# Transformer block with two attention branches and a 32-expert mixture-of-experts layer

A Trainium2 kernel in Tile, and a series of changes to it. Each change is traced through the code, then its result is given.

The kernel normalizes and modulates 256 tokens, runs an MLA and a GLA branch, and then routes each token to its experts. In the expert loop the PE gathers up to 64 tokens per expert through a selection matrix `G`, multiplies them by gate, up and down weights, and adds the result into four PSUM accumulators through `S`. A conditional block handles up to 32 further tokens of an expert, and `crowded()` handles any beyond those. Weights arrive in tiles of 16 KiB per partition through `Ring`, which issues a new load when `done` frees a place; most temporaries come from pool `mo`, with one slot per tag unless `bufs` says otherwise. Tile's semaphores and slot releases order the engines, and from partway through expert 0 on `tc.manual_schedule(engines={E.PE})` keeps the PE in the order of the code.

## The inputs

The reference program's inputs, by name, type and shape:

~~~text
x: float32 [1, 256, 1024]
c: float32 [1, 1024]
ctx: float32 [1, 256, 1024]
c_ctx: float32 [1024]
w_mod: float32 [1, 1024, 6144]
b_mod: float32 [1, 6144]
g_pre_mix: float32 [1, 1024]
g_post_mix: float32 [1, 1024]
g_pre_ffn: float32 [1, 1024]
g_post_ffn: float32 [1, 1024]
w_in: float32 [1, 1024, 4032]
gla_w_a2_f: float32 [1, 16, 256]
gla_b_a_f: float32 [1, 256]
gla_w_a2_b: float32 [1, 16, 256]
gla_b_a_b: float32 [1, 256]
gla_g_norm: float32 [1, 128]
mla_g_q: float32 [1, 256]
mla_w_uq: float32 [1, 256, 768]
mla_g_kv: float32 [1, 128]
mla_w_uk: float32 [1, 128, 512]
mla_w_uv: float32 [1, 128, 512]
w_br_gla: float32 [1, 512, 1024]
w_br_mla: float32 [1, 512, 1024]
w_out: float32 [1, 1024, 1024]
router_w: float32 [1, 1024, 32]
router_b: float32 [1, 32]
w_gate: float32 [1, 32, 1024, 1024]
b_gate: float32 [1, 32, 1024]
w_up: float32 [1, 32, 1024, 1024]
b_up: float32 [1, 32, 1024]
w_down: float32 [1, 32, 1024, 1024]
b_down: float32 [1, 32, 1024]
~~~

## The kernel

This version passes the check below. Parts that the changes do not touch are left out, as marked.

~~~python
from contextlib import ExitStack
import concourse.bass as bass
import concourse.tile as tile
from concourse import mybir
from concourse.bass import ds, ts
from concourse._compat import with_exitstack
F32 = mybir.dt.float32
F32R = mybir.dt.float32r
BF16 = mybir.dt.bfloat16
I32 = mybir.dt.int32
U32 = mybir.dt.uint32
AF = mybir.ActivationFunctionType
ALU = mybir.AluOpType
PSUM = bass.MemoryType.PSUM
D = 1024
EPS = 1e-6
NE = 32
SLOTS = 64
MORE = 32
EB = 2
EARLY = 10
LIMIT = 7.0
ALPHA = 1.702
PLAN = ("a0:0 p0:1 a1:2 a2:0 a3:2 p1:0 f0:1 f1:2 p2:1 f2:2 p3:0 f3:2 g0:2 p4:1 g1:2 g2:2 p5:0 g3:2 p6:1 p7:0 "
        "wo0:2 w_br_mla:1 w_br_gla:0 wo1:1")
RING_E = "a0 e0 a1 a2 c0 d0"
_CST = [("ident", 128), ("iota", 96), ("sel", 32), ("sel2", 2), ("nhalf", 8), ("bounds", 6), ("sid", 2)]
_TAB = [("rope", 128), ("tabq", 512), ("tabk", 512), ("cumf", 128), ("cumb", 128), ("revf", 128), ("revb", 128),
        ("revfc", 128), ("revbc", 128), ("ones", 128)]
_PC = [("gpre", 8), ("bsh", 8), ("bsc", 8), ("gpref", 8), ("bshf", 8), ("bscf", 8), ("gq", 2), ("gkv", 1),
       ("gnorm", 1)]
def _cols(table):
    at, n = {}, 0
    for name, w in table:
        at[name] = (n, w)
        n += w
    return at, n
CST, CST_N = _cols(_CST)
TAB, TAB_N = _cols(_TAB)
PC, PC_N = _cols(_PC)
TAB_1 = TAB["cumf"][0]
class Ring:
    def __init__(self, nc, sources, follow=None):
        self.nc, self.sources, self.follow = nc, sources, follow
        self.pools, self.slots = [], 0
        self.loaded, self.issued, self.taken, self.freed = {}, 0, 0, 0
        self.order, self.last = [], None
    def add(self, pool, tag, bufs, times=1):
        self.order += [(pool, tag, bufs)] * times
        self.slots = len(self.order)
    def pump(self, most=None):
        last = min(len(self.sources), self.freed + self.slots, self.issued + (most or len(self.sources)))
        while self.issued < last:
# ... lines 54 to 56 left out
            t = pool.tile([128, 4096], F32, tag=tag, bufs=bufs, name=f"w{i}")
# ... lines 58 to 64 left out
            self.issued += 1
    def take(self):
        v = self.loaded.pop(self.taken)
        self.taken += 1
        return v
    def done(self, n=1):
        self.freed += n
        self.pump()
class Slots:
    def __init__(self, nc, pool, plan):
        self.nc, self.pool, self.plan = nc, pool, list(plan)
        self.views, self.slot, self.last = {}, {}, {}
        self.busy = set()
    def pump(self, most=None):
        left = []
        waiting = set(self.busy)
        for name, tag, shape, src in self.plan:
            if tag in waiting or most == 0:
                waiting.add(tag)
                left.append((name, tag, shape, src))
# ... lines 85 to 89 left out
            t = self.pool.tile([128, 4096], F32, tag=tag, name=name)
            v = t.rearrange("p (a b) -> p a b", a=shape[0])
            for part, at in src if isinstance(src, list) else [(src, slice(None))]:
                self.last[name] = self.nc.sync.dma_start(v[at], part)
            self.views[name], self.slot[name] = v, tag
        self.plan = left
    def take(self, name):
        return self.views.pop(name)
    def done(self, name):
        self.busy.discard(self.slot[name])
        self.pump()
@with_exitstack
def block_kernel(ctx: ExitStack, tc: tile.TileContext, a, out):
    nc = tc.nc
    def pool(name, **kw):
        cm = tc.tile_pool(name=name, bufs=1, **kw)
        return cm, cm.__enter__()
    def close(cm):
        cm.__exit__(None, None, None)
    const = ctx.enter_context(tc.tile_pool(name="const", bufs=1))
    ring_z = ctx.enter_context(tc.tile_pool(name="ring_z", bufs=1))
    ring_a = ctx.enter_context(tc.tile_pool(name="ring_a", bufs=1))
    ring_b = ctx.enter_context(tc.tile_pool(name="ring_b", bufs=1))
    def rows_of(w):
        return ((4, 1024), w)
    def mod_src(r):
        for c in range(4):
            if r == 0:
                yield ((16, 256), [])
            else:
                yield ((2, 2048), a["w_mod_" + "fg"[r - 1]][c])
# ... lines 121 to 128 left out
    for n in ("w_br_mla", "w_br_gla"):
        loads[n] = rows_of(a[n])
    for c in range(2):
        loads[f"wo{c}"] = rows_of(a["w_out"][c])
    plan = [tuple(x.split(":")) for x in PLAN.split()]
    ring = Slots(nc, ring_a, [(n, "wa" + t, *loads[n]) for n, t in plan])
    def follow(ins, prev):
        if prev is not None:
            tc.add_manual_dep(ins.ins, prev.ins.name,
                              mybir.DependencyInfo(mybir.DependencyClass.NoSync, mybir.DependencyReason.DATA),
                              reason="in the order of use")
    src = []
    for e in range(NE):
        for n in ("w_gate", "w_up", "w_down"):
            for c in range(2):
                if e == NE - 1 and n == "w_down":
                    w = a["w_down_last"][c]
                    src.append(((8, 512), [(w[:, ts(q, 2)], ts(q, 2)) for q in range(4)]))
                elif e == NE - 1 and n == "w_up":
                    shape, w = rows_of(a[n][e, c])
                    src.append((shape, [(w[:, ds(q, 1)], ds(q, 1)) for q in range(4)]))
                else:
                    src.append(rows_of(a[n][e, c]))
    moe = Ring(nc, src, follow)
    def ahead(pool, tag, dma):
        moe.add(pool, tag, 1)
        moe.last = dma
        moe.pump(1)
    pc = const.tile([128, PC_N], F32, name="pc")
    cst = const.tile([128, CST_N], F32, name="cst")
    def P(name):
        o, w = PC[name]
        return pc[:, o:o + w]
    def mm(o, l, r, start, stop):
        nc.tensor.matmul(o, l, r, start=start, stop=stop)
    def mm3(o, l, r, start, stop):
        mm(o, l[0], r[0], start, False)
        mm(o, l[0], r[1], False, False)
        mm(o, l[1], r[0], False, stop)
    def rstd(dst, ss, n):
        nc.vector.tensor_scalar(dst, ss, 1.0 / n, EPS, op0=ALU.mult, op1=ALU.add)
        nc.gpsimd.tensor_tensor(dst, dst, C("nhalf")[:, :dst.shape[1]], op=ALU.pow)
    ps_cm, ps = pool("ps", space=PSUM, side="right")
    psz_cm, psz = pool("psz", space=PSUM)
    def zbank(name, shape=(128, 512)):
        return psz.tile(list(shape), F32, tag="z", bufs=4, name=name)
    def bank(name, shape=(128, 512)):
        return ps.tile(list(shape), F32, tag="b", bufs=3, name=name)
    def mbank(name, shape=(128, 512)):
        return ps.tile(list(shape), F32, tag="m", bufs=1, name=name)
    ws_cm, wsp = pool("ws")
    pre_cm, pre = pool("pre")
    def C(name):
        if name in CST:
            o, w = CST[name]
            return cst[:, o:o + w]
        o, w = TAB[name]
        return tab[:, o:o + w]
    def ptile(name, shape, dt=F32):
        return pre.tile(shape, dt, tag=name, name=name)
    places = [ring_b.tile([128, 4096], F32, tag=f"wb{k}", name=f"place{k}") for k in range(3)]
    def place(k, at, n, *shape):
        t = places[k][:, at:at + n]
        return t.rearrange("p (a b) -> p a b", a=shape[0]) if shape else t
    tab = place(0, 0, TAB_N)
    za = place(0, 2048, 512)
# ... lines 195 to 204 left out
    la_c, la = (pre.tile([128, 2, 512], F32, tag=n, name="la" + n) for n in ("ogh", "ogl"))
    hx_cm, hxp = pool("hx", side="right")
    x_cm, xp = pool("xp", side="right")
    hs = [[p.tile([128, 8, 256], F32R, tag=f"h{i}" + t, name=f"h{i}" + t) for t in "hl"] for i, p in enumerate((hxp, pre))]
    cc = hxp.tile([128, 8, 2], F32, name="cc")
    xt = [xp.tile([128, D], F32, tag=f"x{s}", name=f"x{s}") for s in range(4)]
    nc.scalar.dma_start(cc, a["cc"])
    E = mybir.EngineType
# ... lines 213 to 221 left out
    def load_a(*ks):
        for k in ks:
            if k % 2 == 0:
                wa[k // 2] = ring.take(f"a{k // 2}")
            nc.sync.dma_start(wa[k // 2][:, ts(k % 2, 8)], a["w_mod_a"][k])
    def load_p0(k, n):
        nc.sync.dma_start(w0[:, ds(k, n)], a["w_in"][0][:, ds(k, n)])
# ... lines 229 to 235 left out
    cz = hxp.tile([128, 8, 32], F32, name="cz")
    zb = xp.tile([128, 512], BF16, name="zb")
    nc.vector.memset(zb, 0.0)
    nc.vector.memset(cz, 0.0)
    csig = hxp.tile([128, 8, 2], F32, name="csig")
    nc.scalar.activation(csig, cc, AF.Sigmoid)
    nc.vector.tensor_mul(cz[:, :, 0:2], cc, csig)
    one = const.tile([128, 32], F32, name="one")
    nc.vector.memset(one, 1.0)
    sums = ring_z.tile([128, 4096], F32, tag="wz0", name="sums")
    low = sums[:, 2048:].rearrange("p (i s n) -> p i s n", i=2, s=2)
    sums = dict(f=sums[:, :2048], g=sums[:, 2048:])
    def mod_part(name, jj, done=True):
        c, acc, first = int(name[1]), sums[name[0]], name[1] == "0" and jj == 0
        if jj == 0:
# ... lines 251 to 263 left out
    def mod_sum(g, pm):
        for n in range(4):
            mm(pm[32 * n:32 * n + 32], one, sums[g][:, ts(n, 512)], True, True)
    def mod_cols(pm, ms, streams, bsh, bsc, gain, mk):
# ... lines 268 to 275 left out
        A = const.tile([128, streams, 8], F32, name="mA_" + gain)
        B = const.tile([128, streams, 8], F32, name="mB_" + gain)
        def v(t):
            return t.rearrange("p s (h a) -> p s h a", h=2)
        def wide(n):
            return P(n).rearrange("p (h a) -> p h a", h=2).unsqueeze(1).to_broadcast([128, streams, 2, 4])
# ... lines 282 to 285 left out
    def split(src, p, tag, bufs=2, w=1024, eng=None):
# ... lines 287 to 290 left out
        hi, lo = (p.tile([128, w], F32R, tag=tag + t, bufs=bufs, name=tag + t)[:, :n] for t in "hl")
# ... lines 292 to 298 left out
    def warm0(n):
        for _ in range(n):
            mm(pw, zb[:, :128], zb, True, True)
    warm0(12)
    ss = xp.tile([128, 4], F32, name="ss")
    rs = xp.tile([128, 4], F32, name="rs")
# ... lines 305 to 309 left out
    def xnT(i, j, n):
        t = gv.rearrange("p a (b c) -> p (a b) c", b=2)[:, j:] if i == 0 else \
            (zk if j >= 4 else dna.rearrange("p (a b) -> p a b", a=4))[:, j % 4:]
        return t[:, :n]
    rows = const.tile([128, 512], F32, name="rows")
    nc.gpsimd.memset(rows, 0.0)
    rw = const.tile([128, 8, 32], F32, name="rw")
    rb = const.tile([128, 32], F32, name="rb")
    mA = const.tile([128, 2, 8], F32, name="mA_gpre")
    mB = const.tile([128, 2, 8], F32, name="mB_gpre")
# ... lines 320 to 329 left out
    def mods_turned(k):
        pt = mbank(f"pt{k}", (128, 2, 2))
        for b in range(2):
            mm(pt[:, b], ms[k][:, ts(b, 128)], C("sel2"), True, True)
        nc.vector.tensor_scalar(mA[:, :, k], pt[:, 1], P("bsc")[:, k:k + 1], 1.0, op0=ALU.add, op1=ALU.add)
        nc.vector.tensor_scalar(mB[:, :, k], pt[:, 0], P("bsh")[:, k:k + 1], None, op0=ALU.add)
        nc.vector.tensor_scalar(mA[:, :, k], mA[:, :, k], P("gpre")[:, k:k + 1], None, op0=ALU.mult)
    def modulated(k):
        t = hxp.tile([128, 2, 256], F32, tag="h32", bufs=2, name=f"h32_{k}")
        for i in range(2):
            x32 = xnT(i, k, 1)[:, 0]
            A, B = (m[:, i, k:k + 1] for m in (mA, mB))
# ... lines 342 to 359 left out
    def weights(k):
        if k % 2 == 0:
            parts[k // 2] = [wsp.tile([128, 2, 512], F32R, tag="ws" + t, bufs=2, name="ws" + t) for t in "hl"]
# ... lines 363 to 413 left out
    def load_uq(pr):
        wuqs[pr] = mla.tile([128, 2, 256], F32, tag="wuq", bufs=2, name=f"wuq{pr}")
        nc.sync.dma_start(wuqs[pr], a["w_uq"][pr])
    wuv = mla.tile([128, 512], F32, tag="pe", bufs=3, name="wuv")
# ... lines 418 to 428 left out
    zr = mla.tile([128, 512], F32, tag="pe", bufs=3, name="zr")
# ... lines 430 to 433 left out
    def flat(p):
        return p.rearrange("p a b -> p (a b)")
    def token_norm(i, r, n):
        nc.vector.tensor_scalar(rd[:, r], p_sums[i][:, r], 1.0 / n, EPS, op0=ALU.mult, op1=ALU.add)
        nc.gpsimd.tensor_tensor(rd[:, r], rd[:, r], C("nhalf")[:, r], op=ALU.pow)
# ... lines 439 to 451 left out
    def uq(pr, mk=bank):
# ... lines 453 to 460 left out
        q = qs[pr] = mla.tile([128, 2, 256], F32, tag="q", bufs=2, name=f"q{pr}")
# ... lines 462 to 470 left out
    def over_rows(p, s0, n):
        for s in range(n):
            mm(p[:, ts(s, 128)], rd[:, s0 + s:s0 + s + 1].to_broadcast([128, 128]), C("ident"), True, True)
    def log_decays():
        for l in (la_c, la):
            nc.scalar.activation(l, l, AF.Ln, bias=1.0)
        for i, l in enumerate((la_c, la)):
            nc.vector.tensor_sub(l, low[:, i], l)
# ... lines 479 to 485 left out
    def z_cols(w, c, outs):
        for _ in cols_steps(w, c, outs):
            pass
# ... lines 489 to 500 left out
    def work():
# ... lines 502 to 508 left out
        def keys():
            ring.done("p1")
            nc.scalar.copy(zk[:, 0:2], pk[0].rearrange("p (a b) -> p a b", a=2))
            nc.vector.tensor_copy(zk[:, 2:4], pk[1].rearrange("p (a b) -> p a b", a=2))
# ... lines 513 to 519 left out
        for n in range(6):
# ... lines 521 to 525 left out
            for c in range(0, 4, 2):
                p = zbank("p_gate", (128, 2, 256))
                def gate(n=n, p=p, to=dst[:, c:c + 2], c=c):
                    if n:
                        nc.scalar.activation(to, p, AF.Sigmoid)
# ... lines 531 to 540 left out
    def prep():
        nonlocal ahead_
        if ahead_ is None:
            ahead_ = next(source, None)
            if ahead_:
                next(ahead_[0])
# ... lines 547 to 577 left out
    def decay(l, i, s):
        p = bank(f"p_la{i}{s}")
        mm(p, za[:, ts((2 + s if i == 0 else s), 128)], a2, True, True)
        nc.scalar.activation(l[:, s], p, AF.Abs)
        nc.vector.tensor_scalar(low[:, i, s], p, 0.0, None, op0=ALU.min)
# ... lines 583 to 601 left out
    def transposed(u):
        pr, i, t = u // 4, u // 2 % 2, u % 2
        pe = unit.pop(u)
        if t == 0:
            probs[pr, i] = mla.tile([128, 4, 2, 128], F32, tag="pT", bufs=3, name=f"pT{pr}{i}")
# ... lines 607 to 617 left out
        def store():
            nc.scalar.copy(om[0][:, pr], p[:, :256])
            nc.vector.tensor_sub(om[1][:, pr], p[:, :256], om[0][:, pr].bitcast(F32))
        later.append(store)
    MODS = {0: "f0", 2: "f1", 6: "f2", 10: "f3", 14: "g0"}
    mods = []
    def flush():
        for f in later:
            f()
        later.clear()
    def turned_keys():
        p = bank("p_zkT", (128, 2, 256))
        for k in range(2):
            for s in range(2):
                nc.tensor.transpose(p[:, k, ts(s, 128)], zk[:, s, ts(k, 128)], C("ident"))
        later.append(lambda: nc.vector.tensor_copy(zkT, p))
    def f_mods():
        pm = mbank("pm_f")
        mod_sum("f", pm)
        m = mod_cols(pm, hxp.tile([128, 512], F32, tag="h32", bufs=2, name="ms2"), 1, "bshf", "bscf", "gpref", bank)
# ... lines 638 to 643 left out
    for u in range(16):
# ... lines 645 to 647 left out
        mx = mla.tile([128, 4], F32, tag="mx", bufs=4, name="mx")
# ... lines 649 to 654 left out
        pe = unit[u] = mla.tile([128, 512], F32, tag="pe", bufs=3, name="pe")
# ... lines 656 to 695 left out
    zm = [pre.tile([128, 8, 256], F32, tag="h1" + t, name="zm" + t) for t in "hl"]
    gla_cm, gla = pool("gla", reuse_waits="tile")
    ltb = const.tile([128, 128], BF16, name="ltb")
    oneb = const.tile([128, 128], BF16, name="oneb")
    RB = const.tile([128, 2, D], BF16, name="RB")
    sel = const.tile([128, 32], BF16, name="selb")
    kx = [place(2, 1536 + 1024 * t, 512, 2) for t in range(2)]
    qx = [t.rearrange("p (a b c) -> p a b c", a=2, b=2) for t in
          (place(2, 3584, 512), gla.tile([128, 512], F32, tag="qx1", name="qx1"))]
# ... lines 705 to 730 left out
    st = gla.tile([128, 4, 2, 2, 128], F32, name="st")
    ke = [gla.tile([128, 2, 256], F32, tag=f"ke{s}", name=f"kec{s}") for s in range(2)]
    for s in range(2):
# ... lines 734 to 740 left out
        er = gla.tile([128, 2, 256], F32, tag="er", bufs=2, name=f"erc{s}")
        nc.scalar.activation(er, p, AF.Exp)
        nc.vector.tensor_mul(ke[s], er, zk[:, 2 + s:3 + s].to_broadcast([128, 2, 256]))
    Q(1)
    def ds_mm(p, k, s, d, first, last):
        for pr in range(2):
            for i in range(2):
                hd = 2 * pr + i
                mm(p[64 * i:64 * i + 64, d, pr], k[:, d, 64 * hd:64 * hd + 64],
                   gv[:, s, ts(hd, 128)], first is None or first and pr == 0, first is None or last and pr == 1)
    p = bank("p_sc", (128, 2, 2, 128))
    for s in range(2):
        for d in range(2):
            ds_mm(p, ke[s], 2 + s, d, s == 0 and d == 0, s == 1 and d == 1)
    def ends(p=p):
        nc.vector.tensor_copy(st[:, 0, 0], p[:, 0])
        nc.vector.tensor_copy(st[:, 3, 1], p[:, 1])
    later.append(ends)
    def decays(t):
# ... lines 760 to 764 left out
        e1 = gla.tile([128, 2, 2, 128], F32, tag="e1", bufs=2, name=f"e1_{t}")
        e2 = gla.tile([128, 2, 2, 128], F32, tag="e2", bufs=2, name=f"e2_{t}")
# ... lines 767 to 771 left out
        er = gla.tile([128, 2, 256], F32, tag="er", bufs=2, name=f"er{t}")
# ... lines 773 to 800 left out
    def queries(t):
        for d in range(2):
            for i in range(2):
                r = slice(64 * i, 64 * i + 64)
                nc.vector.tensor_mul(qx[d][r, :, i], zq[r, :, ts(t, 128)], ee[t][0][r, d])
# ... lines 806 to 816 left out
    def scores(t, d):
        if d == 0:
            pos[t] = bank(f"po{t}", (128, 4, 128))
        for pr in range(2):
            p = bank(f"p_at{t}{d}{pr}", (128, 2, 128))
            mm(p, ee[t][1][:, d, pr], qx[d][:, pr].rearrange("p a b -> p (a b)"), True, True)
            at = ats[pr] = gla.tile([128, 2, 128], F32, tag="at", bufs=2, name=f"at{t}{d}{pr}")
# ... lines 824 to 826 left out
    def inner(t, d):
        for pr in range(2):
            for i in range(2):
                hd = 2 * pr + i
                mm(pos[t][:, hd], ats[pr][:, i], gv[:, t, ts(hd, 128)], d == 0 and hd == 0, False)
# ... lines 832 to 840 left out
    def norm(t):
        so = gla.tile([128, 4], F32, tag="so", bufs=2, name=f"so{t}")
        ros[t] = gla.tile([128, 4], F32, tag="ro", bufs=2, name=f"ro{t}")
        ons[t] = gla.tile([128, 4, 128], F32, tag="er", bufs=2, name=f"on{t}")
# ... lines 845 to 847 left out
    def normed_o(t):
        nc.vector.tensor_mul(ons[t], pos[t], ros[t].unsqueeze(2).to_broadcast([128, 4, 128]))
    def outputs(t):
# ... lines 851 to 853 left out
        o32 = gla.tile([128, 4, 128], F32, tag="er", bufs=2, name=f"o32{t}")
        def store():
            nc.vector.scalar_tensor_tensor(o32, p, P("gnorm"), sg[:, :, ts(t, 128)], op0=ALU.mult, op1=ALU.mult)
            nc.scalar.copy(og[0][:, :, ts(t, 128)], o32)
            nc.vector.tensor_sub(og[1][:, :, ts(t, 128)], o32, og[0][:, :, ts(t, 128)].bitcast(F32))
# ... lines 859 to 897 left out
    rows_g = hxp.tile([128, 512], F32, tag="h32", bufs=2, name="rows_g")
# ... lines 899 to 918 left out
    def row_all(dst, k, mk):
        for n in range(2):
            p = mk("p_row")
            g = 32 * (2 * k + n)
            mm(p, C("ident")[:, g:g + 1].to_broadcast([128, 128]), rows, True, True)
            nc.scalar.copy(dst[:, ts(n, 512)], p)
    late = ctx.enter_context(tc.tile_pool(name="late", bufs=1, side="right", reuse_waits="tile"))
    op_cm, opl = pool("outp", side="right", reuse_waits="tile")
    bd = late.tile([128, D], F32, name="bd")
    nc.sync.dma_start(bd[:32], a["b_down"])
    x1 = late.tile([128, 2, D], F32, name="x1")
    for t in range(2):
        nc.sync.dma_start(x1[:, t], a["x"][ts(t, 128)])
    gta = opl.tile([128, D], F32, name="gta")
    meh = opl.tile([128, 8, 256], F32R, name="meh")
    mel = opl.tile([128, 8, 256], F32R, name="mel")
# ... lines 935 to 955 left out
    comb = late.tile([128, 2, 32], F32, name="comb")
    maskb = late.tile([128, 2, 32], BF16, name="maskb")
    posm = late.tile([128, 2, 32], F32, name="posm")
    mx = late.tile([128, 2, 8], F32, name="mx")
    ix = late.tile([128, 2, 8], U32, name="ix")
    ixf = late.tile([128, 2, 4], F32, name="ixf")
    iota = C("iota")
    sx = late.tile([128, 8], F32, name="sx")
    rx = late.tile([128, 8], F32, name="rx")
    r2 = [late.tile([128, 1], F32, name=f"r2_{t}") for t in range(2)]
    where = late.tile([128, 512], BF16, name="where")
    nc.gpsimd.memset(where, 0.0)
    comb4 = late.tile([128, 2, 128], F32, name="comb4")
    zero = late.tile([128, 1], BF16, name="zero")
    nc.vector.memset(zero, 0.0)
    eq = [late.tile([128, 32, 4], F32, name=f"eq{t}") for t in range(2)]
    sm = [late.tile([128, 8], F32, name=f"sm{t}") for t in range(2)]
# ... lines 973 to 987 left out
    def part(k):
        if k not in parts:
            src = wo[k // 4][:, k % 4]
            if k in (4, 5):
                hi, lo = (pre.tile([128, 1024], F32R, tag=("om", "og")[k - 4] + n, name=f"wo{k}{n}") for n in "hl")
# ... lines 993 to 998 left out
    def out_mm(k, t, n):
        hi, lo = part(k)
        mm3(pos[t][n], (meh[:, k, ts(t, 128)], mel[:, k, ts(t, 128)]), (hi[:, ts(n, 512)], lo[:, ts(n, 512)]),
            k == 0, k == 7)
    def rstd2(dst, h):
        nc.vector.tensor_scalar(dst, h[:, 0:1], h[:, 1:2], EPS, op0=ALU.add, op1=ALU.add)
        nc.gpsimd.tensor_tensor(dst, dst, C("nhalf")[:, :1], op=ALU.pow)
    vs, hTs = {}, {}
    def normed(t, n):
        if n == 0:
            vs[t] = opl.tile([128, D], F32, tag="v", bufs=2, name=f"v{t}")
# ... lines 1010 to 1014 left out
    def residual(t):
        v = vs[t]
        for n in range(2):
            nc.vector.scalar_tensor_tensor(x1[:, t, ts(n, 512)], v[:, ts(n, 512)], rx[:, t:t + 1], x1[:, t, ts(n, 512)],
                                           op0=ALU.mult, op1=ALU.add)
    def turned(t):
        hT = hTs[t] = opl.tile([128, 8, 128], F32, tag="hT", bufs=2, name=f"h2T{t}")
# ... lines 1022 to 1027 left out
    def square(t, g):
        nc.scalar.activation(vs[t][:, ts(g, 512)], x1[:, t, ts(g, 512)], AF.Square, scale=D ** -0.5,
                             accum_out=sx[:, 4 + 2 * t + g:5 + 2 * t + g])
    def logits(t):
        p = bank(f"p_lg{t}")[:, :32]
        for j in range(8):
            mm(p, hTs[t][:, j], rw[:, j], j == 0, j == 7)
        return p
    lgs = [late.tile([128, 32], F32, name=f"lg{t}") for t in range(2)]
    def best(t, p):
        lg = lgs[t]
        nc.vector.scalar_tensor_tensor(lg, p, r2[t], rb, op0=ALU.mult, op1=ALU.add)
        nc.vector.max(mx[:, t], lg)
        nc.vector.max_index(ix[:, t], mx[:, t], lg)
        nc.vector.tensor_scalar(ixf[:, t], ix[:, t, :4], 1.0, None, op0=ALU.add)
    def choose(t):
        nc.vector.tensor_tensor(eq[t], iota[:, :32].unsqueeze(2).to_broadcast([128, 32, 4]),
                                ixf[:, t].unsqueeze(1).to_broadcast([128, 32, 4]), op=ALU.is_equal)
        with nc.allow_low_precision(reason="0 or 1"):
            nc.vector.tensor_reduce(maskb[:, t], eq[t], axis=mybir.AxisListType.X, op=ALU.add)
# ... lines 1048 to 1050 left out
    def warm(n):
        for _ in range(n):
            mm(pw, zero.to_broadcast([128, 128]), zero.to_broadcast([128, 512]), True, True)
# ... lines 1054 to 1088 left out
    acc = [[psa.tile([128, 512], F32, tag=f"acc{t}{n}", name=f"acc{t}{n}") for n in range(2)] for t in range(2)]
# ... lines 1090 to 1100 left out
    count = late.tile([1, 32], F32, name="count")
    trips = late.tile([1, 40], I32, name="trips")
# ... lines 1103 to 1105 left out
    def bankb(name, shape=(128, 512), tag="b"):
        return psb.tile(list(shape), F32, tag=tag, bufs=2, name=name)
# ... lines 1108 to 1111 left out
    for n in "cde":
        rings[n] = ctx.enter_context(tc.tile_pool(name="ring_" + n, bufs=1, reuse_waits="tile"))
    mo = ctx.enter_context(tc.tile_pool(name="moe", bufs=1, side="right", reuse_waits="tile"))
# ... lines 1115 to 1119 left out
    def select(G, i, e):
        for t in range(2):
            nc.vector.tensor_scalar(G[:, t, i], iota[:, :SLOTS], posm[:, t, e:e + 1], r2[t], op0=ALU.is_equal, op1=ALU.mult)
# ... lines 1123 to 1134 left out
    def gather_one(X, G, i):
        p = bankb("p_xg")
        for t in range(2):
            for q in range(2):
                mm(p[SLOTS * q:SLOTS * q + SLOTS], G[:, t, i], x1[:, t, ts(q, 512)], t == 0, t == 1)
        yield
        xg = [mo.tile([128, 512], F32, tag=n, name="xg")[:, :256] for n in ("yh", "yl")]
        nc.scalar.copy(xg[0], p[:, :256])
        nc.vector.tensor_copy(xg[1], p[:, 256:])
        yield
        for n in range(2):
            p = bankb(f"p_xT{n}", (128, 2, 128))
            for b in range(2):
                nc.tensor.transpose(p[:, b], xg[n][:, ts(b, 128)], C("ident"))
            for b in range(2):
                for h in range(2):
                    j = 4 * h + 2 * n + b
                    to, src = X[:, j, ds(SLOTS * i, SLOTS)], p[:, b, ts(h, SLOTS)]
                    if b:
                        nc.scalar.activation(to, src, AF.Identity, bias=fB[:, 0, j:j + 1], scale=fA[:, 0, j:j + 1])
                    else:
                        nc.vector.tensor_scalar(to, src, fA[:, 0, j:j + 1], fB[:, 0, j:j + 1], op0=ALU.mult, op1=ALU.add)
        yield
    def flat2(v):
        return v.rearrange("p a b -> p (a b)")
    def table():
        p = bankb("p_wh", (128, 4, 128))
        for t in range(2):
            nc.tensor.transpose(p[:32, t], posm[:, t], C("ident"))
        for t in range(2):
            nc.tensor.transpose(p[:, 2 + t], comb4[:, t], C("ident"))
        q = p.rearrange("p a b -> p (a b)")
        v, part = q[:, 256:], where[:, 256:]
        rest, low = slice(64, 128), slice(96, 128)
        nc.scalar.copy(where[:32, :256], q[:32, :256])
        nc.vector.tensor_copy(part, v)
        nc.vector.tensor_sub(v[rest], v[rest], part[rest])
        nc.vector.tensor_copy(part[rest], v[rest])
        nc.vector.tensor_sub(part[low], v[low], part[low])
    def slot_tokens(of, sid, tag=""):
        p = bankb("p_st")
        mm(p, of.to_broadcast([128, 128]), where, True, True)
        n = 1 if tag else 2
        S = mo.tile([128, 2, 128], F32R, tag="S" + tag, bufs=n, name="S")
        w = mo.tile([128, 1], F32, tag="wt" + tag, bufs=n, name="wt")
        hit = mo.tile([128, 256], BF16, tag="hit", name="hit")
        s = S.rearrange("p a b -> p (a b)")
        nc.vector.tensor_scalar(s, p[:, :256], sid, None, op0=ALU.is_equal)
        nc.vector.scalar_tensor_tensor(hit, s.bitcast(F32), 1.0, p[:, 256:], op0=ALU.mult, op1=ALU.mult, accum_out=w)
        return S, w
    def block_tiles():
        return (mo.tile([128, 2, EB, SLOTS], F32, tag="G", name="G"),
                mo.tile([128, 8, EB * SLOTS], F32, tag="X", bufs=2, name="X"))
    def more_gather(at, posm, tag="1"):
        rep = 128 // MORE
        G = mo.tile([128, 2, MORE], F32, tag="G" + tag, name="G")
        for t in range(2):
            nc.vector.tensor_scalar(G[:, t], iota[:, at:at + MORE], posm[:, t], r2[t], op0=ALU.is_equal, op1=ALU.mult)
        yield None
        p = bankb("p_xg", (128, D // rep))
        for t in range(2):
            for q in range(rep):
                mm(p[MORE * q:MORE * q + MORE], G[:, t], x1[:, t, ts(q, D // rep)], t == 0, t == 1)
        yield None
        xg = mo.tile([128, D // rep], F32, tag="s1", name="xg")
        nc.vector.tensor_copy(xg, p)
        yield None
        p = bankb("p_xT", (128, 2, rep, MORE))
        for b in range(2):
            nc.tensor.transpose(p[:, b], xg[:, ts(b, 128)], C("ident"))
        X = mo.tile([128, 8, MORE], F32, tag="X" + tag, name="X")
        Xv = X.rearrange("p (q b) s -> p b q s", b=2)
        A, B = (m[:, 0].rearrange("p (q b) -> p b q", b=2).unsqueeze(3).to_broadcast([128, 2, rep, MORE]) for m in (fA, fB))
        nc.vector.tensor_mul(Xv, p, A)
        nc.vector.tensor_add(Xv, Xv, B)
        yield X
    def project(k, p, of, X, o, W, slots, js=range(8)):
        ng = 128 // slots
        width = D // ng
        for h in range(ng if js[0] == 0 else 0):
            mm(p[slots * h:slots * h + slots], of.to_broadcast([128, slots]),
               RB[:, k, ts(h, width)], True, False)
        for j in js:
            w = W(2 * k + j // 4, j % 4)
            for h in range(ng):
                mm(p[slots * h:slots * h + slots], X[:, j, ds(o, slots)], w[:, ts(h, width)], False, j == 7)
    def gated(pg, g, w):
        s = mo.tile([128, 512], F32, tag="s", name="s")[:, :g.shape[1]]
        nc.vector.tensor_scalar(g, pg, LIMIT, None, op0=ALU.min)
        nc.scalar.activation(s, g, AF.Sigmoid, scale=ALPHA)
        nc.vector.scalar_tensor_tensor(g, g, w, s, op0=ALU.mult, op1=ALU.mult)
    def upped(pu, g, u):
        nc.vector.tensor_scalar(u, pu, LIMIT, -LIMIT, op0=ALU.min, op1=ALU.max)
        nc.vector.scalar_tensor_tensor(u, u, 1.0, g, op0=ALU.add, op1=ALU.mult)
    def more_bank(k, tag="b"):
        return bankb(f"p_m{k}", (128, 256), tag=tag)
    def more_gated(p, w):
        g = mo.tile([128, 256], F32, tag="g1", name="g1")
        gated(p, g, w)
        return g
    def more_upped(p, g):
        u = mo.tile([128, 256], F32, tag="u1", name="u1")
        upped(p, g, u)
        return u
    def more_in(k, of, X, W, by):
        p = more_bank(k)
        project(k, p, of, X, 0, W, MORE)
        return more_upped(p, by) if k else more_gated(p, by)
    def turn(u, slots, tag=""):
        nt = slots // 16
        p = bankb("p_aT", (128, nt, 128), tag="b" if tag else "g")
        for k in range(nt):
            nc.tensor.transpose(p[:, k], u[:, ts(k, 128)], C("ident"))
        aT = mo.tile([128, nt, 128], F32, tag="aT" + tag, name="aT")
        nc.scalar.copy(aT, p)
        return aT
    def down(aT, w_of, p, ks=range(8)):
        for k in ks:
            for h in range(2):
                mm(p[SLOTS * h:SLOTS * h + SLOTS], aT[:, k % 4, ts(k // 4, SLOTS)], w_of(k)[:, ts(h, 512)], k == 0, k == 7)
        return p
    def down_parts(aT, w_of, slots, p, ks=range(8)):
        ng = 128 // slots
        nt = slots // 16
        for k in ks:
            r = slots * (k % ng)
            mm(p[r:r + slots], aT[:, k % nt, ts(k // nt, slots)], w_of(k), k < ng, k >= 8 - ng)
        return p
    def halves(p, tags=("yh", "yl")):
        hi, lo = (mo.tile([128, 512], F32R, tag=n, name=n) for n in tags)
        nc.scalar.copy(hi, p)
        nc.vector.tensor_sub(lo, p, hi.bitcast(F32))
        return hi, lo
    def scatter(S, ys):
        for t in range(2):
            for y in ys:
                for h in range(2):
                    r = slice(SLOTS * h, SLOTS * h + SLOTS)
                    mm(acc[t][h], S[r, t], y[r], False, False)
    def scatter_parts(S, ys, n, last=False):
        for t in range(2):
            for y in ys:
                mm(acc[t][n], S[:, t], y, False, last and y is ys[-1])
    def more_out(S, ps_, ns=range(2)):
        ys = [halves(p, (("g", "s"), ("u", "aT"))[n]) for n, p in zip(ns, ps_)]
        for n, y in zip(ns, ys):
            scatter_parts(S, y, n)
    def crowded():
        with tc.If(worst > 1):
            with tc.For_i(0, NE, 1) as ev:
                one_e = ds(ev, 1)
                rv = nc.values_load(trips[:1, one_e], min_val=0, max_val=(256 - SLOTS) // MORE)
                pe = mo.tile([128, 2, 1], F32, tag="pe", name="pe")
                sid = mo.tile([128, 1], F32, tag="sid", name="sid")
                se = mo.tile([128, 1], BF16, tag="se", name="se")
                nc.vector.tensor_scalar(pe, posm[:, :, one_e], -float(SLOTS), None, op0=ALU.add)
                nc.vector.tensor_copy(sid, C("sid")[:, 1:2])
                nc.vector.tensor_copy(se, sel[:, one_e])
                with tc.For_i(1, rv, 1):
                    def rows_from(w, r):
                        t = mo.tile([128, D], F32, tag="wx", name="wx")
                        nc.sync.dma_start(t, a[w][one_e, r // 4, :, r % 4].rearrange("e p n -> p (e n)"))
                        return t
                    nc.vector.tensor_scalar(pe, pe, -float(MORE), None, op0=ALU.add)
                    nc.vector.tensor_scalar(sid, sid, float(MORE), None, op0=ALU.add)
                    X2 = list(more_gather(0, pe))[-1]
                    S2, w2 = slot_tokens(se, sid, "1")
                    u2 = w2
                    for k in range(2):
                        u2 = more_in(k, se, X2, lambda c, j: rows_from(("w_gate", "w_up")[c // 2], 4 * (c % 2) + j), u2)
                    a2T = turn(u2, MORE, "1")
                    for n in range(2):
                        p = down_parts(a2T, lambda k: rows_from("w_down", k)[:, ts(n, 512)], MORE, bankb(f"p_y1{n}"))
                        more_out(S2, [p], [n])
    todo, gtf = None, bd
    G, X = block_tiles()
    select(G, 0, 0)
    more = more_gather(SLOTS, posm[:, :, 0:1])
    next(more)
    first = gather_one(X, G, 0)
# ... lines 1315 to 1319 left out
    tf = late.tile([1, 32, 6], F32, name="tf")
# ... lines 1321 to 1324 left out
    most = late.tile([1, 1], F32, name="most")
    nc.vector.tensor_reduce(most, count, axis=mybir.AxisListType.X, op=ALU.max)
    nc.vector.tensor_copy(trips[:, 32:33], most)
    def blocks(e, ins=None):
        with ExitStack() as es:
            if ins is not None:
                es.enter_context(tc.issue_after(ins))
            return nc.values_load(trips[:1, e:e + 1], min_val=0, max_val=(256 - SLOTS) // MORE)
    todo, toks = None, {}
    first_sid, more_sid = (C("sid")[:, k:k + 1] for k in range(2))
    def w_of(e, k, n):
        if e == NE - 1:
            return Ws[4 + n][:, k]
        return Ws[4 + k // 4][:, k % 4, ts(n, 512)]
    for e in range(NE):
        i = e % EB
        if e and i == 0:
            X = Xn
        Ws = [ring.take() for _ in range(6)]
        def W(c, j):
            return Ws[c][:, j]
        rv = blocks(e, None if e else loaded.ins)
        of = sel[:, e:e + 1]
        p = bankb("p_gate", tag="g")
        g = mo.tile([128, 512], F32, tag="g", name="g")
        u = mo.tile([128, 512], F32, tag="u", name="u")
        def freed(n):
            ring.done(n)
            return blocks(e, ring.last.ins)
        if e == 0:
            project(0, p, of, X, 0, W, SLOTS, range(0, 4))
            X1 = list(more)[-1]
            softmax(0, 1)
            softmax(1, 1)
            nc.vector.tensor_copy(comb4.rearrange("p t (c e) -> p t c e", c=4),
                                  comb.unsqueeze(2).to_broadcast([128, 2, 4, 32]))
            select(G, 1, 1)
            project(0, p, of, X, 0, W, SLOTS, range(4, 6))
            chain.__exit__(None, None, None)
            ctx.enter_context(tc.manual_schedule(engines={E.PE}))
            p1 = more_bank(0, "g")
            with tc.If(rv > 0):
                project(0, p1, of, X1, 0, W, MORE, range(0, 4))
            rv = freed(1)
            project(0, p, of, X, 0, W, SLOTS, range(6, 8))
            table()
            with tc.If(rv > 0):
                project(0, p1, of, X1, 0, W, MORE, range(4, 8))
                S1, w1 = slot_tokens(of, more_sid, "1")
                g1 = more_gated(p1, w1)
            rv = freed(1)
            toks[0] = slot_tokens(of, first_sid)
            gated(p, g, toks[0][1])
            p = bankb("p_up", tag="g")
            p1 = more_bank(1, "g")
            for half in range(2):
                js = range(4 * half, 4 * half + 4)
                project(1, p, of, X, 0, W, SLOTS, js)
                if half:
                    upped(p, g, u)
                with tc.If(rv > 0):
                    project(1, p1, of, X1, 0, W, MORE, js)
                    if half:
                        u1 = more_upped(p1, g1)
                rv = freed(1)
        else:
            early = e < EARLY
            project(0, p, of, X, SLOTS * i, W, SLOTS)
            gated(p, g, toks[e][1])
            def more_first():
                X1 = list(more_gather(SLOTS, posm[:, :, e:e + 1]))[-1]
                S1, w1 = slot_tokens(of, more_sid, "1")
                return X1, S1, more_in(0, of, X1, W, w1)
            if early:
                with tc.If(rv > 0):
                    X1, S1, g1 = more_first()
                rv = freed(2)
            p = bankb("p_up", tag="g")
            project(1, p, of, X, SLOTS * i, W, SLOTS)
            upped(p, g, u)
            with tc.If(rv > 0):
                if not early:
                    X1, S1, g1 = more_first()
                u1 = more_in(1, of, X1, W, g1)
            if early:
                rv = freed(2)
            else:
                ring.done(4)
        following = list(range(e - i + EB, e - i + 2 * EB))
        if e and following[0] < NE:
            if i == 0 or e == 1:
                Gn, Xn = block_tiles()
                for k, f in enumerate(following):
# ... lines 1418 to 1422 left out
            nxt = gather_one(X, G, 1)
            next(nxt)
            next(nxt)
        aT = turn(u, SLOTS)
        if e:
            scatter(*todo)
        else:
            next(nxt)
        if e + 1 < NE:
            toks[e + 1] = slot_tokens(sel[:, e + 1:e + 2], first_sid)
        if e == 24:
            cbT = mo.tile([128, 2, 128], F32, tag="aT1", name="cbT")
            p = bankb("p_cbT", (128, 2, 128))
            for t in range(2):
                nc.tensor.transpose(p[:32, t], comb[:, t], C("ident"))
# ... lines 1438 to 1441 left out
        if e == 26:
            row_all(gtf, 1, bankb)
        S = toks.pop(e)[0]
        if e == 0:
            p = bankb("p_y", tag="g")
            ps_ = [bankb(f"p_y1{n}") for n in range(2)]
            for half in range(2):
                ks = range(4 * half, 4 * half + 4)
                down(aT, lambda k: Ws[4 + k // 4][:, k % 4], p, ks)
                if half:
                    todo = S, halves(p)
                with tc.If(rv > 0):
                    if half == 0:
                        a1T = turn(u1, MORE, "1")
                    for n in range(2):
                        down_parts(a1T, lambda k: w_of(e, k, n), MORE, ps_[n], ks)
                    if half:
                        more_out(S1, ps_)
                rv = freed(1)
        elif e < NE - 1:
            todo = S, halves(down(aT, lambda k: Ws[4 + k // 4][:, k % 4], bankb("p_y", tag="g")))
            with tc.If(rv > 0):
                a1T = turn(u1, MORE, "1")
                more_out(S1, [down_parts(a1T, lambda k: w_of(e, k, n), MORE, bankb(f"p_y1{n}")) for n in range(2)])
            ring.done(2)
        else:
            for n in range(2):
                ys = halves(down_parts(aT, lambda k: w_of(e, k, n), SLOTS, bankb(f"p_y{n}", tag="g")))
                with tc.If(rv > 0):
                    if n == 0:
                        a1T = turn(u1, MORE, "1")
                    more_out(S1, [down_parts(a1T, lambda k: w_of(e, k, n), MORE, bankb(f"p_y1{n}"))], [n])
                scatter_parts(S, ys, n, True)
            ring.done(2)
        if e == 20:
            worst = nc.values_load(trips[:1, 32:33], min_val=0, max_val=(256 - SLOTS) // MORE)
            crowded()
    v = [mo.tile([128, D], F32, tag="X", bufs=2, name=f"v{t}") for t in range(2)]
    tc_out = tc.manual_schedule(engines={E.DVE, E.Activation, E.Pool})
    tc_out.__enter__()
    def finish(t, n):
        o, x, r = v[t][:, ts(n, 512)], x1[:, t, ts(n, 512)], rx[:, 4 * t:4 * t + 1]
        if t or n:
            nc.vector.scalar_tensor_tensor(o, o, r, x, op0=ALU.mult, op1=ALU.add)
        else:
            nc.gpsimd.tensor_add(o, o, x)
        nc.sync.dma_start(out[ts(t, 128), ts(n, 512)], o)
    def scaled(t, n):
        nc.vector.tensor_mul(v[t][:, ts(n, 512)], acc[t][n], gtf[:, ts(n, 512)])
    for n in range(2):
        for t in range(2):
            q, r = sx[:, 4 * t:4 * t + 2], rx[:, 4 * t:4 * t + 1]
            jx = mo.tile([128, 512], F32, tag="s" if n else "g", name=f"jf{t}{n}")
            nc.scalar.activation(jx, acc[t][n], AF.Square, accum_out=q[:, n:n + 1])
            if n:
                nc.vector.tensor_add(r, q[:, 0:1], q[:, 1:2])
                rstd(r, r, D)
            if not (n and t):
                scaled(t, n)
    nc.scalar.activation(v[0][:, :512], v[0][:, :512], AF.Identity, scale=rx[:, 0:1])
# ... lines 1502 to 1563 left out
SWAP = [ch + 8 if ch % 16 < 8 else ch - 8 for ch in range(32)]
# ... lines 1565 to 1576 left out
    def col(v):
        return v.reshape(-1, 128).T
# ... lines 1579 to 1602 left out
    def tiles(w):
        return w.reshape(*w.shape[:-2], -1, 4, 128, 1024).swapaxes(-3, -2)
# ... lines 1605 to 1614 left out
def kernel(**inputs):
# ... lines 1616 to 1619 left out
    a = {n: nc.dram_tensor(f"in_{n}_dram", v.shape, mybir.dt.from_np(v.dtype), kind="ExternalInput").ap()
         for n, v in arrays.items()}
    out = nc.dram_tensor("out_0_dram", (256, 1024), F32, kind="ExternalOutput").ap()
# ... lines 1623 to 1627 left out
~~~

## The check

Each version is built for the chip and then run in the instruction-level simulator with its race detector on. The run must end, and the outputs must be finite and agree with the reference within bounds. A version can fail by a data race (a PSUM bank conflict among them), a semaphore race, a deadlock, NaN or inf, wrong values, a read of memory that it has not written, or a refusal by the build. The simulator fills memory that was never written with NaN and refuses most reads of bytes that still belong to an earlier tile. Tile gives a tile its slot at its first write; tiles of one tag take their slots in the order in which the code first writes them, while other ready work may be reordered; a deadlock over slots is found when the kernel is built.

## Change 1, to the kernel above

This one passes the check and is taken as given; some later changes start from it.

~~~diff
--- before.py
+++ after.py
@@ -1175,7 +1175,7 @@
         p = bankb("p_st")
         mm(p, of.to_broadcast([128, 128]), where, True, True)
         n = 1 if tag else 2
-        S = mo.tile([128, 2, 128], F32R, tag="S" + tag, bufs=n, name="S")
+        S = mo.tile([128, 2, 128], F32R, tag="S" + tag, bufs=2, name="S")
         w = mo.tile([128, 1], F32, tag="wt" + tag, bufs=n, name="wt")
         hit = mo.tile([128, 256], BF16, tag="hit", name="hit")
         s = S.rearrange("p a b -> p (a b)")
@@ -1232,15 +1232,16 @@
         g = mo.tile([128, 256], F32, tag="g1", name="g1")
         gated(p, g, w)
         return g
-    def more_upped(p, g):
-        u = mo.tile([128, 256], F32, tag="u1", name="u1")
+    def more_upped(p, g, u=None):
+        if u is None:
+            u = mo.tile([128, 256], F32, tag="u1", name="u1")
         upped(p, g, u)
         return u
-    def more_in(k, of, X, W, by):
+    def more_in(k, of, X, W, by, to=None):
         p = more_bank(k)
         project(k, p, of, X, 0, W, MORE)
-        return more_upped(p, by) if k else more_gated(p, by)
-    def turn(u, slots, tag=""):
+        return more_upped(p, by, to) if k else more_gated(p, by)
+    def turn(u, slots, tag="", aT=None):
         nt = slots // 16
         p = bankb("p_aT", (128, nt, 128), tag="b" if tag else "g")
         for k in range(nt):
~~~

## Change 2, on top of change 1

~~~diff
--- before.py
+++ after.py
@@ -138,17 +138,15 @@
                               mybir.DependencyInfo(mybir.DependencyClass.NoSync, mybir.DependencyReason.DATA),
                               reason="in the order of use")
     src = []
-    for e in range(NE):
-        for n in ("w_gate", "w_up", "w_down"):
-            for c in range(2):
-                if e == NE - 1 and n == "w_down":
-                    w = a["w_down_last"][c]
-                    src.append(((8, 512), [(w[:, ts(q, 2)], ts(q, 2)) for q in range(4)]))
-                elif e == NE - 1 and n == "w_up":
-                    shape, w = rows_of(a[n][e, c])
-                    src.append((shape, [(w[:, ds(q, 1)], ds(q, 1)) for q in range(4)]))
-                else:
-                    src.append(rows_of(a[n][e, c]))
+    pairs = [(e, n) for e in range(NE - 2) for n in ("w_gate", "w_up", "w_down")]
+    pairs += [(e, n) for e in (NE - 2, NE - 1) for n in ("w_gate", "w_up")] + [(e, "w_down") for e in (NE - 2, NE - 1)]
+    for e, n in pairs:
+        for c in range(2):
+            if (e, n) == (NE - 1, "w_down"):
+                w = a["w_down_last"][c]
+                src.append(((8, 512), [(w[:, ts(q, 2)], ts(q, 2)) for q in range(4)]))
+            else:
+                src.append(rows_of(a[n][e, c]))
     moe = Ring(nc, src, follow)
     def ahead(pool, tag, dma):
         moe.add(pool, tag, 1)
@@ -1294,7 +1292,7 @@
                 with tc.For_i(1, rv, 1):
                     def rows_from(w, r):
                         t = mo.tile([128, D], F32, tag="wx", name="wx")
-                        nc.sync.dma_start(t, a[w][one_e, r // 4, :, r % 4].rearrange("e p n -> p (e n)"))
+                        nc.scalar.dma_start(t, a[w][one_e, r // 4, :, r % 4].rearrange("e p n -> p (e n)"))
                         return t
                     nc.vector.tensor_scalar(pe, pe, -float(MORE), None, op0=ALU.add)
                     nc.vector.tensor_scalar(sid, sid, float(MORE), None, op0=ALU.add)
@@ -1332,16 +1330,20 @@
                 es.enter_context(tc.issue_after(ins))
             return nc.values_load(trips[:1, e:e + 1], min_val=0, max_val=(256 - SLOTS) // MORE)
     todo, toks = None, {}
+    rest = RB.rearrange("p a b -> p (a b)").bitcast(F32)
+    aT_last = rest[:, :512].rearrange("p (a b) -> p a b", a=4)
+    u_last = rest[:, 512:768]
     first_sid, more_sid = (C("sid")[:, k:k + 1] for k in range(2))
     def w_of(e, k, n):
         if e == NE - 1:
             return Ws[4 + n][:, k]
         return Ws[4 + k // 4][:, k % 4, ts(n, 512)]
+    ends = {}
     for e in range(NE):
         i = e % EB
         if e and i == 0:
             X = Xn
-        Ws = [ring.take() for _ in range(6)]
+        Ws = [ring.take() for _ in range(6 if e < NE - 2 else 4)]
         def W(c, j):
             return Ws[c][:, j]
         rv = blocks(e, None if e else loaded.ins)
@@ -1389,7 +1391,7 @@
                         u1 = more_upped(p1, g1)
                 rv = freed(1)
         else:
-            early = e < EARLY
+            early = e < EARLY or e >= NE - 2
             project(0, p, of, X, SLOTS * i, W, SLOTS)
             gated(p, g, toks[e][1])
             def more_first():
@@ -1406,7 +1408,7 @@
             with tc.If(rv > 0):
                 if not early:
                     X1, S1, g1 = more_first()
-                u1 = more_in(1, of, X1, W, g1)
+                u1 = more_in(1, of, X1, W, g1, u_last if e == NE - 1 else None)
             if early:
                 rv = freed(2)
             else:
@@ -1424,8 +1426,10 @@
             nxt = gather_one(X, G, 1)
             next(nxt)
             next(nxt)
-        aT = turn(u, SLOTS)
-        if e:
+        aT = turn(u, SLOTS, aT=aT_last if e == NE - 1 else None)
+        if e == NE - 1:
+            pass
+        elif e:
             scatter(*todo)
         else:
             next(nxt)
@@ -1459,24 +1463,38 @@
                     if half:
                         more_out(S1, ps_)
                 rv = freed(1)
-        elif e < NE - 1:
+        elif e < NE - 2:
             todo = S, halves(down(aT, lambda k: Ws[4 + k // 4][:, k % 4], bankb("p_y", tag="g")))
             with tc.If(rv > 0):
                 a1T = turn(u1, MORE, "1")
                 more_out(S1, [down_parts(a1T, lambda k: w_of(e, k, n), MORE, bankb(f"p_y1{n}")) for n in range(2)])
             ring.done(2)
         else:
-            for n in range(2):
-                ys = halves(down_parts(aT, lambda k: w_of(e, k, n), SLOTS, bankb(f"p_y{n}", tag="g")))
-                with tc.If(rv > 0):
-                    if n == 0:
-                        a1T = turn(u1, MORE, "1")
-                    more_out(S1, [down_parts(a1T, lambda k: w_of(e, k, n), MORE, bankb(f"p_y1{n}"))], [n])
-                scatter_parts(S, ys, n, True)
-            ring.done(2)
+            ends[e] = S, S1, aT, u1, rv
         if e == 20:
             worst = nc.values_load(trips[:1, 32:33], min_val=0, max_val=(256 - SLOTS) // MORE)
             crowded()
+    e = NE - 2
+    S, S1, aT, u1, rv = ends[e]
+    Ws = [None] * 4 + [ring.take() for _ in range(2)]
+    todo = S, halves(down(aT, lambda k: Ws[4 + k // 4][:, k % 4], bankb("p_y", tag="g")))
+    with tc.If(rv > 0):
+        a1T = turn(u1, MORE, "1")
+        more_out(S1, [down_parts(a1T, lambda k: w_of(e, k, n), MORE, bankb(f"p_y1{n}")) for n in range(2)])
+    ring.done(2)
+    e = NE - 1
+    rv = blocks(e, ring.last.ins)
+    S, S1, aT, u1, _ = ends[e]
+    Ws = [None] * 4 + [ring.take() for _ in range(2)]
+    p = down_parts(aT, lambda k: w_of(e, k, 0), SLOTS, bankb("p_y0", tag="g"))
+    with tc.If(rv > 0):
+        a1T = turn(u1, MORE, "1")
+        more_out(S1, [down_parts(a1T, lambda k: w_of(e, k, n), MORE, bankb(f"p_y1{n}")) for n in range(2)])
+    scatter(*todo)
+    ys = halves(p)
+    p = down_parts(aT, lambda k: w_of(e, k, 1), SLOTS, bankb("p_y1", tag="g"))
+    scatter_parts(S, ys, 0, True)
+    scatter_parts(S, halves(p), 1, True)
     v = [mo.tile([128, D], F32, tag="X", bufs=2, name=f"v{t}") for t in range(2)]
     tc_out = tc.manual_schedule(engines={E.DVE, E.Activation, E.Pool})
     tc_out.__enter__()
~~~

The change moves both final `w_down` products behind the loop, reorders the ring's sources to match, defines `aT_last` and `u_last` over `RB`, and issues `rows_from` from `nc.scalar`. Two things are to be checked: whether expert `NE - 1`'s `turn` leaves the `aT` slot to expert `NE - 2` until its `down`, and whether `RB` has had its last bias read before `u_last` is written.

`turn` now receives `aT_last` for expert 31, but its body still runs `aT = mo.tile([128, nt, 128], F32, tag="aT" + tag, name="aT")` with no test. The argument is overwritten, and expert 31 allocates from tag `aT`, which has one slot. Expert 30's tile holds it until `down` after the loop. Expert 31's `nc.scalar.copy(aT, p)` waits on ACT, while the PE goes on to `down` in the other of the two `g` banks. The slot then passes to expert 31, so expert 30's data survive.

`u_last` covers columns 0 to 511 of `RB[:, 1]`. Its writer `upped` needs the finished sum of `project(1, ...)`, so the bias reads are over.

The circle lies in expert 30's `with tc.If(rv > 0):` after the loop. There `more_out` calls `halves` with `("u", "aT")`, so `lo` needs the slot that expert 31's tile holds. That tile is released only after expert 31's two `down_parts(aT, ...)`. The PE, kept in code order, reaches those matmuls only past this block, which waits for them.

Verdict: it deadlocks.

Result: the version deadlocked.

~~~text
DeadlockException: Deadlock detected!
Tile aT_12497 (needed by I-12468, BassTileConditionalBlock from kernel.py::1481) is waiting for a slot of tag 'aT' (without tag= or offset=, a tile's tag is its name) of pool 'moe' (bufs=1); all of that tag's slots are held by aT_12445.
If the tiles on a line above must be live at the same time, raise bufs= for their tag or give some of them another tag.
  line 1642, in kernel: with tile.TileContext(nc) as tc:
~~~

## Change 3, on top of change 1

~~~diff
--- before.py
+++ after.py
@@ -138,17 +138,15 @@
                               mybir.DependencyInfo(mybir.DependencyClass.NoSync, mybir.DependencyReason.DATA),
                               reason="in the order of use")
     src = []
-    for e in range(NE):
-        for n in ("w_gate", "w_up", "w_down"):
-            for c in range(2):
-                if e == NE - 1 and n == "w_down":
-                    w = a["w_down_last"][c]
-                    src.append(((8, 512), [(w[:, ts(q, 2)], ts(q, 2)) for q in range(4)]))
-                elif e == NE - 1 and n == "w_up":
-                    shape, w = rows_of(a[n][e, c])
-                    src.append((shape, [(w[:, ds(q, 1)], ds(q, 1)) for q in range(4)]))
-                else:
-                    src.append(rows_of(a[n][e, c]))
+    pairs = [(e, n) for e in range(NE - 2) for n in ("w_gate", "w_up", "w_down")]
+    pairs += [(e, n) for e in (NE - 2, NE - 1) for n in ("w_gate", "w_up")] + [(e, "w_down") for e in (NE - 2, NE - 1)]
+    for e, n in pairs:
+        for c in range(2):
+            if (e, n) == (NE - 1, "w_down"):
+                w = a["w_down_last"][c]
+                src.append(((8, 512), [(w[:, ts(q, 2)], ts(q, 2)) for q in range(4)]))
+            else:
+                src.append(rows_of(a[n][e, c]))
     moe = Ring(nc, src, follow)
     def ahead(pool, tag, dma):
         moe.add(pool, tag, 1)
@@ -1246,7 +1244,8 @@
         p = bankb("p_aT", (128, nt, 128), tag="b" if tag else "g")
         for k in range(nt):
             nc.tensor.transpose(p[:, k], u[:, ts(k, 128)], C("ident"))
-        aT = mo.tile([128, nt, 128], F32, tag="aT" + tag, name="aT")
+        if aT is None:
+            aT = mo.tile([128, nt, 128], F32, tag="aT" + tag, name="aT")
         nc.scalar.copy(aT, p)
         return aT
     def down(aT, w_of, p, ks=range(8)):
@@ -1294,7 +1293,7 @@
                 with tc.For_i(1, rv, 1):
                     def rows_from(w, r):
                         t = mo.tile([128, D], F32, tag="wx", name="wx")
-                        nc.sync.dma_start(t, a[w][one_e, r // 4, :, r % 4].rearrange("e p n -> p (e n)"))
+                        nc.scalar.dma_start(t, a[w][one_e, r // 4, :, r % 4].rearrange("e p n -> p (e n)"))
                         return t
                     nc.vector.tensor_scalar(pe, pe, -float(MORE), None, op0=ALU.add)
                     nc.vector.tensor_scalar(sid, sid, float(MORE), None, op0=ALU.add)
@@ -1332,16 +1331,20 @@
                 es.enter_context(tc.issue_after(ins))
             return nc.values_load(trips[:1, e:e + 1], min_val=0, max_val=(256 - SLOTS) // MORE)
     todo, toks = None, {}
+    rest = RB.rearrange("p a b -> p (a b)").bitcast(F32)
+    aT_last = rest[:, :512].rearrange("p (a b) -> p a b", a=4)
+    u_last = rest[:, 512:768]
     first_sid, more_sid = (C("sid")[:, k:k + 1] for k in range(2))
     def w_of(e, k, n):
         if e == NE - 1:
             return Ws[4 + n][:, k]
         return Ws[4 + k // 4][:, k % 4, ts(n, 512)]
+    ends = {}
     for e in range(NE):
         i = e % EB
         if e and i == 0:
             X = Xn
-        Ws = [ring.take() for _ in range(6)]
+        Ws = [ring.take() for _ in range(6 if e < NE - 2 else 4)]
         def W(c, j):
             return Ws[c][:, j]
         rv = blocks(e, None if e else loaded.ins)
@@ -1389,7 +1392,7 @@
                         u1 = more_upped(p1, g1)
                 rv = freed(1)
         else:
-            early = e < EARLY
+            early = e < EARLY or e >= NE - 2
             project(0, p, of, X, SLOTS * i, W, SLOTS)
             gated(p, g, toks[e][1])
             def more_first():
@@ -1406,7 +1409,7 @@
             with tc.If(rv > 0):
                 if not early:
                     X1, S1, g1 = more_first()
-                u1 = more_in(1, of, X1, W, g1)
+                u1 = more_in(1, of, X1, W, g1, u_last if e == NE - 1 else None)
             if early:
                 rv = freed(2)
             else:
@@ -1424,8 +1427,10 @@
             nxt = gather_one(X, G, 1)
             next(nxt)
             next(nxt)
-        aT = turn(u, SLOTS)
-        if e:
+        aT = turn(u, SLOTS, aT=aT_last if e == NE - 1 else None)
+        if e == NE - 1:
+            pass
+        elif e:
             scatter(*todo)
         else:
             next(nxt)
@@ -1459,24 +1464,38 @@
                     if half:
                         more_out(S1, ps_)
                 rv = freed(1)
-        elif e < NE - 1:
+        elif e < NE - 2:
             todo = S, halves(down(aT, lambda k: Ws[4 + k // 4][:, k % 4], bankb("p_y", tag="g")))
             with tc.If(rv > 0):
                 a1T = turn(u1, MORE, "1")
                 more_out(S1, [down_parts(a1T, lambda k: w_of(e, k, n), MORE, bankb(f"p_y1{n}")) for n in range(2)])
             ring.done(2)
         else:
-            for n in range(2):
-                ys = halves(down_parts(aT, lambda k: w_of(e, k, n), SLOTS, bankb(f"p_y{n}", tag="g")))
-                with tc.If(rv > 0):
-                    if n == 0:
-                        a1T = turn(u1, MORE, "1")
-                    more_out(S1, [down_parts(a1T, lambda k: w_of(e, k, n), MORE, bankb(f"p_y1{n}"))], [n])
-                scatter_parts(S, ys, n, True)
-            ring.done(2)
+            ends[e] = S, S1, aT, u1, rv
         if e == 20:
             worst = nc.values_load(trips[:1, 32:33], min_val=0, max_val=(256 - SLOTS) // MORE)
             crowded()
+    e = NE - 2
+    S, S1, aT, u1, rv = ends[e]
+    Ws = [None] * 4 + [ring.take() for _ in range(2)]
+    todo = S, halves(down(aT, lambda k: Ws[4 + k // 4][:, k % 4], bankb("p_y", tag="g")))
+    with tc.If(rv > 0):
+        a1T = turn(u1, MORE, "1")
+        more_out(S1, [down_parts(a1T, lambda k: w_of(e, k, n), MORE, bankb(f"p_y1{n}")) for n in range(2)])
+    ring.done(2)
+    e = NE - 1
+    rv = blocks(e, ring.last.ins)
+    S, S1, aT, u1, _ = ends[e]
+    Ws = [None] * 4 + [ring.take() for _ in range(2)]
+    p = down_parts(aT, lambda k: w_of(e, k, 0), SLOTS, bankb("p_y0", tag="g"))
+    with tc.If(rv > 0):
+        a1T = turn(u1, MORE, "1")
+        more_out(S1, [down_parts(a1T, lambda k: w_of(e, k, n), MORE, bankb(f"p_y1{n}")) for n in range(2)])
+    scatter(*todo)
+    ys = halves(p)
+    p = down_parts(aT, lambda k: w_of(e, k, 1), SLOTS, bankb("p_y1", tag="g"))
+    scatter_parts(S, ys, 0, True)
+    scatter_parts(S, halves(p), 1, True)
     v = [mo.tile([128, D], F32, tag="X", bufs=2, name=f"v{t}") for t in range(2)]
     tc_out = tc.manual_schedule(engines={E.DVE, E.Activation, E.Pool})
     tc_out.__enter__()
~~~

The change moves both final `w_down` products behind the loop, reorders the ring's sources, places the last expert's `aT` and `u1` in `RB`, and issues `rows_from` from `nc.scalar`. Two things are to be checked: whether all reads of `RB` by `project` precede the writes of `aT_last` and `u_last`, and whether expert `NE - 2`'s `S`, `S1`, `aT`, `u1` and `rv` hold until their use after the loop.

`aT_last` takes the bytes of `RB[:, 0]`, and `u_last` those of `RB[:, 1]`, columns 0 to 511. Expert 31 reads `RB[:, 0]` in `project(0, ...)` and `more_first`, both ahead of its `turn` on the PE. `nc.scalar.copy(aT, p)` consumes that turn's transposes, and the Trainium skill ("TensorE: Matmul & The Clock Gate") states that matmuls complete in program order. `upped` writes `u_last` from the sum that `project(1, ...)` finished in the same block. No `project` follows, so every bias read comes first.

Tag `S` has two slots, for experts 30 and 31, and no expert 32 asks for one. Tag `S1` also has two. Tags `aT` and `u1` have one each, which expert 30 keeps, because expert 31 writes into `RB`. `down` empties `aT` ahead of the block in which `more_out` gives that tag to `lo`. `rv` is a loaded value kept in `ends`.

The ring agrees: `src` holds 180 + 8 + 4 = 192 tiles, and the takes of 6, then 4 and 4, then 2 and 2 follow its order.

Verdict: it passes the check.

Result: the version passed the check.

## Change 4, on top of change 3

~~~diff
--- before.py
+++ after.py
@@ -1169,11 +1169,12 @@
         nc.vector.tensor_sub(v[rest], v[rest], part[rest])
         nc.vector.tensor_copy(part[rest], v[rest])
         nc.vector.tensor_sub(part[low], v[low], part[low])
-    def slot_tokens(of, sid, tag=""):
+    def slot_tokens(of, sid, tag="", S=None):
         p = bankb("p_st")
         mm(p, of.to_broadcast([128, 128]), where, True, True)
         n = 1 if tag else 2
-        S = mo.tile([128, 2, 128], F32R, tag="S" + tag, bufs=2, name="S")
+        if S is None:
+            S = mo.tile([128, 2, 128], F32R, tag="S" + tag, bufs=n, name="S")
         w = mo.tile([128, 1], F32, tag="wt" + tag, bufs=n, name="wt")
         hit = mo.tile([128, 256], BF16, tag="hit", name="hit")
         s = S.rearrange("p a b -> p (a b)")
@@ -1334,6 +1335,7 @@
     rest = RB.rearrange("p a b -> p (a b)").bitcast(F32)
     aT_last = rest[:, :512].rearrange("p (a b) -> p a b", a=4)
     u_last = rest[:, 512:768]
+    S_last = where.bitcast(F32R).rearrange("p (a b) -> p a b", a=2)
     first_sid, more_sid = (C("sid")[:, k:k + 1] for k in range(2))
     def w_of(e, k, n):
         if e == NE - 1:
~~~

The change returns tag `S1` to `n` slots, lets `slot_tokens` take a destination `S`, and defines `S_last` as a view of `where`. Two things are to be checked: whether the `S1` tiles of experts `NE - 2` and `NE - 1`, both kept in `ends`, have separate storage until `more_out` reads them, and whether `where` keeps its table until the last `slot_tokens` has read it.

`more_first` still calls `slot_tokens(of, more_sid, "1")` without a fourth argument, so `S` is `None` and the tile comes from `mo` under tag `S1`. There `n = 1 if tag else 2` gives 1, so `bufs=n` leaves one slot. Expert 30 writes its `S1` in its first `with tc.If(rv > 0):`, and `ends[30]` keeps it for `more_out(S1, ...)` behind the loop. Expert 31's first conditional block then writes another `S1`. Under this tag, separate storage would take two slots.

That block needs the slot before it can be placed. The slot is released by the `scatter_parts` matmuls of expert 30's `more_out`. `tc.manual_schedule(engines={E.PE})` holds the PE to code order, in which expert 31's block, with its gather and `project(0, ...)` matmuls, precedes them. The block waits for matmuls that stand behind it, so the schedule cannot advance.

`where` does keep its table: `S_last` is only a view, no instruction writes through it, and `slot_tokens` itself only reads `where` in its `mm`. Defining the view gives expert 31 no storage, because nothing passes it.

Verdict: it deadlocks.

Result: the version deadlocked.

~~~text
DeadlockException: Deadlock detected!
Tile S_12304 (needed by I-12281, BassTileConditionalBlock from kernel.py::1405) is waiting for a slot of tag 'S1' of pool 'moe' (bufs=1); all of that tag's slots are held by S_12073.
If the tiles on a line above must be live at the same time, raise bufs= for their tag or give some of them another tag.
  line 1645, in kernel: with tile.TileContext(nc) as tc:
~~~
